# A change to a kernel

A Trainium2 kernel in raw Bass. Each change is traced through the code before it is run; then its result is given, and at the end why.

## The inputs

From the reference program:

~~~python
D_MODEL = 1024
BATCH = 1
SEQ = 1024
DEPTH = 1
HEAD_DIM = 64
N_HEADS = 8
N_KV_HEADS = 2
GQA_GROUP = N_HEADS // N_KV_HEADS
ATTN_WIDTH = N_HEADS * HEAD_DIM
KV_WIDTH = N_KV_HEADS * HEAD_DIM
POOL_WIDTH = D_MODEL // 2
POOL_WINDOWS = (2, 4, 8, 16)
N_POOL_GROUPS = len(POOL_WINDOWS)
POOL_GROUP_DIM = POOL_WIDTH // N_POOL_GROUPS
MAX_POOL_WINDOW = max(POOL_WINDOWS)
IN_WIDTH = ATTN_WIDTH + 2 * KV_WIDTH + POOL_WIDTH
MIX_WIDTH = ATTN_WIDTH + POOL_WIDTH
WINDOW = 128
BLOCK = 128
ROT_DIM = HEAD_DIM // 4
ROPE_THETA = 500000.0
D_FF = 4 * D_MODEL
N_MOD = 6
EPS = 1e-6
MAX_START = 1024
kernel_name = "hybrid_swa_sink_pool_adaln_block"
_drawn_inputs = setup_inputs
def setup_inputs(seed: int = 0) -> dict:
    key = jax.random.key(seed)
    ks = jax.random.split(key, 20)
    f32 = jnp.float32
    nrm = lambda k, shape, s: jax.random.normal(k, shape, f32) * s
    x = nrm(ks[0], (BATCH, SEQ, D_MODEL), 1.0)
    c = nrm(ks[1], (BATCH, D_MODEL), 1.0)
    start = jax.random.randint(ks[2], (BATCH, 1), 0, MAX_START, dtype=jnp.int32)
    positions = (start + jnp.arange(SEQ, dtype=jnp.int32)[None, :]).astype(jnp.int32)
    return {
        "x": x,
        "c": c,
        "positions": positions,
        "w_ada": nrm(ks[3], (DEPTH, D_MODEL, N_MOD * D_MODEL), 0.5 * D_MODEL ** -0.5),
        "b_ada": nrm(ks[4], (DEPTH, N_MOD * D_MODEL), 0.01),
        "norm1_g": 1.0 + nrm(ks[5], (DEPTH, D_MODEL), 0.05),
        "w_in": nrm(ks[6], (DEPTH, D_MODEL, IN_WIDTH), D_MODEL ** -0.5),
        "q_norm_g": 1.0 + nrm(ks[7], (DEPTH, HEAD_DIM), 0.05),
        "k_norm_g": 1.0 + nrm(ks[8], (DEPTH, HEAD_DIM), 0.05),
        "attn_sinks": nrm(ks[9], (DEPTH, N_HEADS), 0.5),
        "pool_w": nrm(ks[10], (DEPTH, N_POOL_GROUPS, POOL_GROUP_DIM, POOL_GROUP_DIM), POOL_GROUP_DIM ** -0.5),
        "pool_scale": 1.0 + nrm(ks[11], (DEPTH, POOL_WIDTH), 0.1),
        "w_o": nrm(ks[12], (DEPTH, MIX_WIDTH, D_MODEL), MIX_WIDTH ** -0.5),
        "norm2_g": 1.0 + nrm(ks[13], (DEPTH, D_MODEL), 0.05),
        "w_mlp_in": nrm(ks[14], (DEPTH, D_MODEL, D_FF), D_MODEL ** -0.5),
        "w_mlp_out": nrm(ks[15], (DEPTH, D_FF, D_MODEL), D_FF ** -0.5),
    }
def setup_inputs(seed=0):
    import zlib
    import numpy as np
    out = dict(_drawn_inputs(seed))
    spreads = {}
    factors = {'b_ada': 3.505,
     'norm1_g': 5.162,
     'q_norm_g': 8.0,
     'k_norm_g': 8.0,
     'attn_sinks': 200.0,
     'pool_scale': 2.726,
     'norm2_g': 7.256}
    for name, (base, spread) in spreads.items():
        noise = np.random.default_rng([zlib.crc32(name.encode()), seed]).standard_normal(out[name].shape)
        drawn = base * np.exp(spread * noise) if base else spread * noise
        out[name] = __import__('jax').numpy.asarray(drawn.astype(out[name].dtype))
    for name, factor in factors.items():
        out[name] = (out[name] * factor).astype(out[name].dtype)
    return out
~~~

## The kernel

This version passes the check below. Parts that the changes do not touch are left out, as marked.

~~~python
from contextlib import ExitStack
import concourse.bass as bass
import numpy as np
from concourse import mybir
P = 128
F32 = mybir.dt.float32
F32R = mybir.dt.float32r
BF16 = mybir.dt.bfloat16
I32 = mybir.dt.int32
ALU = mybir.AluOpType
ACT = mybir.ActivationFunctionType
AX_X = mybir.AxisListType.X
HEAD_DIM = 64
# ... lines 14 to 28 left out
def bcast(ap, axis, n):
    a = ap.unsqueeze(axis)
    shape = list(a.shape)
    shape[axis] = n
    return a.to_broadcast(shape)
def build(nc, x, c, positions, w_ada, b_ada, norm1_g, w_in, q_norm_g, k_norm_g, attn_sinks,
          pool_w, pool_scale, w_o, norm2_g, w_mlp_in, w_mlp_out, out):
    S, D = x.shape[1], x.shape[2]
    IN = w_in.shape[2]
    FF = w_mlp_in.shape[2]
    NH = attn_sinks.shape[1]
    PW = pool_scale.shape[1]
    AW = NH * HEAD_DIM
    KVW = (IN - AW - PW) // 2
    NKV = KVW // HEAD_DIM
    G = NH // NKV
    NP = pool_w.shape[1]
    NT = S // P
    KD = D // P
    NBLK = FF // FB
    NK = KD // 2
    HS = S // 2
    BAND = P + MAX_WINDOW
    NHD = NH + 2 * NKV
    QKV = AW + 2 * KVW
    SCALE = HEAD_DIM ** -0.5
# ... lines 55 to 62 left out
    with ExitStack() as ctx:
        def sem(name):
            return ctx.enter_context(nc.semaphore(name))
        def sb(name, shape, dt=F32):
            return ctx.enter_context(nc.sbuf_tensor(name, shape, dt))
        KB = 1024
        def over(name, shape, at, dt=F32):
            with ExitStack() as hold:
                if at:
                    hold.enter_context(nc.sbuf_tensor(name + "_below", [P, at // 4], F32))
                return hold.enter_context(nc.sbuf_tensor(name, shape, dt))
        ident = sb("ident", [P, P])
        ones = sb("ones", [P, P])
        small = sb("small", [P, 256])
        cols = sb("cols", [P, 72])
        a1, b1, a2, b2 = (small[:, 8 * j:8 * j + 8] for j in range(4))
        silu = small[:, 32:40]
        ctmp = small[:, 40:48]
        ssx = small[:, 48:56]
        rx = small[:, 56:64]
# ... lines 83 to 89 stand in the diff
        earg = small[:, 124:132]
        es = small[:, 132:140]
        den = small[:, 140:148]
# ... lines 93 to 98 stand in the diff
        acc = over("acc", [P, D], AT_ACC)
        with ExitStack() as mix_ctx:
            mix_ctx.enter_context(nc.sbuf_tensor("below_mix", [P, AT_R // 4], F32))
            def mb(name, shape, dt=F32):
                return mix_ctx.enter_context(nc.sbuf_tensor(name, shape, dt))
            wih = mb("w_in_hi", [P, KD, IN], F32R)
            wil = mb("w_in_lo", [P, KD, IN], F32R)
            xh = mb("xh", [P, 2, D])
            hTh = mb("hT_hi", [P, KD, P], F32R)
            hTl = mb("hT_lo", [P, KD, P], F32R)
            qkn = mb("qkn", [P, NHD, HEAD_DIM])
            squares = mb("squares", [P, D])
            qT = mb("qT", [P, NH, P], F32R)
            kT = mb("kT", [P, NKV, 2, 2, P], F32R)
            vv = mb("vv", [P, 4, NKV, 2, HEAD_DIM], F32R)
            pr = mb("probs", [P, NKV, G, 2 * P])
            pTh = mb("pT_hi", [P, NKV, 2, G, P], F32R)
# ... lines 116 to 122 left out
            gqk = mb("gqk", [P, 2, HEAD_DIM])
# ... lines 124 to 136 left out
        g2b = over("g2_rows", [P, D], AT_TOP)
# ... lines 138 to 153 left out
        yR = over("y_first", [P, 4, HS], AT_H + 32 * KB)
        yU = over("y_second", [P, 4, HS], AT_H + 40 * KB)
        xq = over("x2_quads", [P, 2, 4, HS], AT_H + 48 * KB)
        ytmp = over("y_temps", [P, 2, HS], AT_ACC)
# ... lines 158 to 160 left out
        psum = ctx.enter_context(nc.psum_tensor("psum", [P, 8, 512], F32))
        windows = psum[:, 1:3, 0:2 * BAND].rearrange("p b (g s) -> p b g s", s=BAND)
        def bank(j):
            return psum[:, j, :]
        def banks(j):
            return psum[:, j:j + 2, :].rearrange("p b n -> p (b n)")
# ... lines 167 to 177 left out
        place = {piece: n for n, piece in enumerate(stream)}
        assert EARLY % WIDE == RING and (len(stream) - EARLY) % RING == 0
# ... lines 180 to 186 stand in the diff
            if n < EARLY:
                return n % WIDE, n // WIDE + 1, n - WIDE
# ... lines 189 to 220 left out
        u_done, u_kept = sem("u_done"), sem("u_kept")
        band_done, pooled_kept, pout_done, pout_kept = sem("band_done"), sem("pooled_kept"), sem("pout_done"), sem("pout_kept")
# ... lines 223 to 229 stand in the diff
                                                       sem("den_ready"), sem("normed"))
        p_turned, pT_hi, pT_lo, pv_done, attn_kept = (sem("p_turned"), sem("pT_hi_ready"), sem("pT_lo_ready"),
# ... lines 232 to 251 left out
        step_done, tile_done = sem("step_done"), sem("tile_done")
        y_first, y_mixed = sem("y_first_kept"), sem("y_mixed")
        xq_in = [sem("xq_in0"), sem("xq_in1")]
        out_quad = [sem("out_quad0"), sem("out_quad1"), sem("out_quad2")]
        own = {e: sem(f"own_{e}") for e in ("act", "dve", "pool")}
# ... lines 257 to 262 stand in the diff
            return bank(7) if kv == 0 and i < NT - 2 else bank(0)
        def p_blocks(i, kv, blk=None):
# ... lines 265 to 270 stand in the diff
        HEAD_HI = ((0, "A11"), (0, "A12"), (0, "A21"), (0, "A22"), (1, "A11"), (1, "A21"), (1, "A12"), (1, "A22"))
        HEAD_SUMS = ((0, "C11"), (0, "C21"), (1, "C11"), (1, "C21"), "B12", (0, "C12"), (0, "C22"), (1, "C12"), (1, "C22"))
# ... lines 273 to 276 left out
        UP_NEXT = ("P1", "P5", "P6", "P2", "P7", "P4", "P3")
        MIX = ("U2", "U3", "C22", "C21", "C12", "S3", "S1", "S2", "S4")
        SQUARES = ("A22", "A12", "A21")
        W1_SUMS = ("S1", "S2", "S3", "S4")
        DOWN = ("P1", "P6", "P2", "P7", "P5", "P4", "P3")
        W2_LOADS = {"P1": ("B11",), "P6": ("B22", "B12", "B11"), "P2": ("B21",), "P7": (), "P5": ("B12", "B11"),
                    "P4": ("B11", "B21"), "P3": ("B22",)}
        STEPS = len(DOWN) * NBLK
        LAST = 4
        Y_STEPS = ([("U2", j) for j in range(4)] + [(n, j) for j in range(4) for n in ("Y11g", "Y11")]
                   + [("U3", j) for j in range(4)] + [(n, j) for j in range(4) for n in ("Y22s", "E", "Y22g", "Y22")]
# ... lines 288 to 332 left out
        def w2_summed_by(eng, n):
            if step_name(n) in ("P6", "P5", "P4", "P3"):
                eng.wait_ge(w2_summed, sum(step_name(m) in ("P6", "P5", "P4", "P3") for m in range(n + 1)))
# ... lines 336 to 341 left out
        class Chain:
            def __init__(self, eng, s, base=0):
                self.eng, self.s, self.n, self.base = eng, s, 0, base
            def step(self, ins):
                ins.then_inc(self.s, 1)
                self.n += 1
            def wait(self):
                self.eng.wait_ge(self.s, self.base + self.n)
# ... lines 350 to 405 left out
        def _(sp):
# ... lines 407 to 424 left out
            sp.dma_start(gqk[:, 0, :], q_norm_g.to_broadcast([P, HEAD_DIM])).then_inc(params_in, 16)
            sp.dma_start(gqk[:, 1, :], k_norm_g.to_broadcast([P, HEAD_DIM])).then_inc(params_in, 16)
            sp.dma_start(sink, attn_sinks.to_broadcast([P, NH])).then_inc(params_in, 16)
# ... lines 428 to 435 left out
            for n in range(place[("wo", 0)], len(stream)):
                kind, k = stream[n]
                if (kind, k) == ("wo", 4):
                    sp.wait_ge(kv_done, NT)
                    sp.dma_start(g1b[:, :], b_ada[:, G1 * D:G1 * D + D].to_broadcast([P, D])).then_inc(g1_in, 16)
# ... lines 441 to 454 left out
            def load_g2(k):
# ... lines 456 to 459 left out
                if k == KD:
                    sp.dma_start(g2in[:, :], b_ada[:, G2 * D:G2 * D + D].to_broadcast([P, D])).then_inc(g2_in, 16)
# ... lines 462 to 480 left out
            def load_step(n):
# ... lines 482 to 484 left out
                else:
                    sp.wait_ge(w1_lo if n < 2 else up_done, (7 * kept_count(NBLK - 2), 7 * kept_count(NBLK - 1), up_count(NBLK - 1, "P5"),
# ... lines 487 to 490 left out
                for j, quad in enumerate(W2_LOADS[name]):
                    i, h = int(quad[1]) - 1, int(quad[2]) - 1
                    sp.dma_start(raw2[s][:, 1 + j, :], w2[f, i, :, HS * h:HS * h + HS]).then_inc(raw2_in[s], 16)
            def load_x2(part, first, h):
                for j in range(4):
                    sp.dma_start(xq[:, part, j, :], x2_scr[first + j, :, HS * h:HS * h + HS]).then_inc(xq_in[part], 16)
            def store_out(part, first, h, name):
                for j in range(4):
                    sp.wait_ge(y_mixed, Y_COUNT[name, j])
                    sp.dma_start(out_rows[(first + j) * P:(first + j + 1) * P, HS * h:HS * h + HS],
                                 xq[:, part, j, :]).then_inc(out_quad[part], 16)
# ... lines 502 to 551 left out
            for j in range(4):
                sp.wait_ge(y_mixed, Y_COUNT["Y12", j])
                sp.dma_start(out_rows[j * P:(j + 1) * P, HS:D], yU[:, j, :]).then_inc(out_quad[2], 16)
# ... lines 555 to 558 left out
        def _(act):
            act.wait_ge(c_in, 16)
            nc.scalar.activation(ctmp, cin, ACT.Exp, scale=-1.0).then_inc(exp_c, 1)
# ... lines 562 to 565 left out
            def square_x(t):
# ... lines 567 to 569 left out
                nc.scalar.activation(junk, xh[:, t % 2, :], ACT.Square,
                                     accum_out=ssx[:, t:t + 1]).then_inc(x_squared, 1)
            def scale_x(t):
                act.wait_ge(x_root, t + 1)
                nc.scalar.activation(xh[:, t % 2, :], xh[:, t % 2, :], ACT.Copy,
                                     scale=rx[:, t:t + 1]).then_inc(x_scaled, 1)
# ... lines 576 to 616 left out
            def hi_pT(i, kv):
# ... lines 618 to 620 left out
                for blk in range(1 if i == 0 else 2):
                    nc.scalar.copy(pTh[:, kv, blk, :, :].rearrange("p h q -> p (h q)"), bank(4 + blk)).then_inc(pT_hi, 1)
# ... lines 623 to 630 left out
            def exps(i, kv):
                act.wait_ge(max_ready, 2 * i + kv + 1)
                w = P if i == 0 else 2 * P
# ... lines 634 to 640 stand in the diff
                if i >= 1:
                    act.wait_ge(scored, 2 * i)
                for e in range(2):
                    r = slice(64 * e, 64 * e + 64)
                    nc.scalar.copy(qT[r, :, :].rearrange("p (m e) q -> p m e q", e=2)[:, :, e, :],
                                   bank(1)[r, :].rearrange("p (m q) -> p m q", q=P))
                nc.scalar.copy(kT[:, :, 0, i % 2, :],
                               psum[:, 2, 0:NKV * P].rearrange("p (g n) -> p g n", g=NKV)).then_inc(qk_hi, 1)
            def keep_pout(i):
                act.wait_ge(pout_done, i + 1)
                nc.scalar.copy(slots[:, i, D - PW:D], bank(7)).then_inc(pout_kept, 1)
# ... lines 652 to 663 left out
            def keep_u(t):
# ... lines 665 to 667 left out
                nc.scalar.copy(usb[:, t % 2, :], bank(0)).then_inc(u_kept, 1)
            def square_q(t):
                act.wait_ge(q_done, t + 1)
                if t >= 1:
                    act.wait_ge(qk_sums, t)
                nc.scalar.activation(squares[:, 0:AW], bank(6), ACT.Square).then_inc(q_squared, 1)
            def square_kv(t):
# ... lines 675 to 677 left out
                nc.scalar.activation(squares[:, AW:AW + KVW], psum[:, 3, 0:KVW], ACT.Square).then_inc(kv_squared, 1)
            def hi_v(t):
                if t >= 4:
                    act.wait_ge(pv_done, 2 * (t - 2))
                nc.scalar.copy(vv[:, t % 4, :, 0, :],
                               psum[:, 3, KVW:2 * KVW].rearrange("p (g d) -> p g d", g=NKV)).then_inc(v_hi, 1)
# ... lines 684 to 743 left out
            def square_x2(i):
# ... lines 745 to 747 left out
                nc.scalar.activation(junk2, slots[:, i, :], ACT.Square,
                                     accum_out=ss2[:, i:i + 1]).then_inc(x2_squared, 1)
            def scale_x2(i):
                act.wait_ge(x2_root, i + 1)
                nc.scalar.activation(hx[:, :], slots[:, i, :], ACT.Copy, scale=r2[:, i:i + 1]).then_inc(x2_scaled, 1)
# ... lines 753 to 755 left out
            def make_h2_half(i):
                act.wait_ge(x2_turned, 2 * i + 2)
                for j in range(4):
                    k = NK + j
                    ins = nc.scalar.activation(h2F[:, i, 1, k, :], x2T_bank(i, 1)[:, j * P:(j + 1) * P], ACT.Identity,
                                               bias=b2[:, k:k + 1], scale=a2[:, k:k + 1])
# ... lines 762 to 776 left out
            def keep_head(b, c_):
# ... lines 778 to 784 left out
                nc.scalar.activation(act_quad(quad), bank(HEAD_BANK[b, c_]), ACT.Relu).then_inc(head_relu, 1)
# ... lines 786 to 844 left out
            def keep_first(b):
# ... lines 846 to 848 left out
                else:
                    act.wait_ge(up_mixed, mix_count(b - 1, "U3"))
                nc.scalar.copy(upt[:, 0, :], bank(4 * (b % 2))).then_inc(first_kept, 1)
            def keep_c11(b):
                act.wait_ge(up_done, up_count(b, "P2"))
                if b > HEAD:
                    act.wait_ge(c11_kept, kept_count(b - 1))
                nc.scalar.activation(upt[:, 1, :], bank(4 * (b % 2)), ACT.Relu).then_inc(c11_relu, 1)
# ... lines 857 to 870 left out
            def hi_step(n):
                raw2_landed(act, n)
                w2_summed_by(act, n)
                if n >= OPS2:
                    act.wait_ge(tile_done, 4 * (n - OPS2 + 1))
                else:
                    act.wait_ge(up_done, up_count(*((NBLK - 2, "P2"), (NBLK - 1, "P6"), (NBLK - 1, "P5"), (NBLK - 1, "P6"),
# ... lines 878 to 944 left out
            for n in range(5, STEPS):
                hi_step(n)
                if n == NBLK + 4:
                    for j in range(4):
                        act.wait_ge(tile_done, 4 * (NBLK - 1) + j + 1)
                        nc.scalar.copy(yR[:, j, :], bank(j)).then_inc(y_first, 1)
        @block.vector
        def _(dve):
# ... lines 953 to 957 left out
            own_d.wait()
            own_d.step(v.reciprocal(ctmp, ctmp))
            own_d.wait()
            own_d.step(v.tensor_tensor(silu, cin, ctmp, ALU.mult))
            own_d.wait()
            def add_piece(target_acc, piece, k, done):
                a = landed(dve, piece)
                if k == 0:
                    v.tensor_scalar(target_acc, a, silu[:, 0:1], None, ALU.mult).then_inc(done, 1)
                else:
                    v.scalar_tensor_tensor(out=target_acc, in0=a, scalar=silu[:, k:k + 1], in1=target_acc,
                                           op0=ALU.mult, op1=ALU.add).then_inc(done, 1)
            def angles():
# ... lines 971 to 977 left out
                own_d.wait()
                own_d.step(v.tensor_scalar(a1_, a0, float(1 / (2 * np.pi)), ROUND_MAGIC, ALU.mult, ALU.add))
                own_d.wait()
                own_d.step(v.tensor_scalar(a2_, a1_, -ROUND_MAGIC, None, ALU.add))
                own_d.wait()
                for part in (TWO_PI_1, TWO_PI_2, TWO_PI_3):
                    own_d.step(v.scalar_tensor_tensor(out=a0, in0=a2_, scalar=-part, in1=a0, op0=ALU.mult, op1=ALU.add))
                    own_d.wait()
                own_d.step(v.tensor_scalar(a0, a0, PI_LIMIT, -PI_LIMIT, ALU.min, ALU.max))
                own_d.wait()
                own_d.step(v.tensor_scalar(a3, a0, -1.0, None, ALU.mult))
                own_d.wait()
                own_d.step(v.tensor_tensor(a3, a3, a0, ALU.max))
                own_d.wait()
                v.tensor_scalar(a1_, a3, -1.0, float(np.pi / 2), ALU.mult, ALU.add).then_inc(angles_ready, 1)
            for n in range(2 * KD):
# ... lines 994 to 999 left out
                else:
                    a = landed(dve, ("sc1", KD - 1))
                    for h in range(2):
                        cut = slice(512 * h, 512 * h + 512)
                        v.scalar_tensor_tensor(out=acc_sc[:, cut], in0=a[:, cut], scalar=silu[:, KD - 1:KD],
                                               in1=acc_sc[:, cut], op0=ALU.mult, op1=ALU.add).then_inc(mod_summed, 1)
# ... lines 1006 to 1008 left out
                if n == KD + 2:
                    dve.wait_ge(rows_turned, 1)
                    v.tensor_copy(cols[:, :], psum[:, 4, 0:72]).then_inc(cols_ready, 1)
# ... lines 1012 to 1017 left out
            def scale_1(h):
# ... lines 1019 to 1021 left out
                own_d.wait()
                own_d.step(v.tensor_tensor(a1[:, c4], a1[:, c4],
                                           cols[:, 8 * SC1 + 4 * h:8 * SC1 + 4 * h + 4], ALU.add))
                own_d.wait()
                v.scalar_tensor_tensor(out=a1[:, c4], in0=a1[:, c4], scalar=1.0, in1=cols[:, 48 + 4 * h:52 + 4 * h],
                                       op0=ALU.add, op1=ALU.mult).then_inc(a1_ready, 1)
# ... lines 1028 to 1081 left out
            def maxes(i, kv):
# ... lines 1083 to 1088 left out
                elif kv == 0:
                    dve.wait_ge(mask_ready, 1)
                for h in range(G):
                    ins = v.tensor_tensor_reduce(out=pr[:, kv, h, 0:w], in0=banks(4)[:, 256 * h:256 * h + w],
                                                 in1=mask[:, m0:m0 + w], scale=1.0, scalar=-3e38, op0=ALU.add, op1=ALU.max,
# ... lines 1094 to 1101 stand in the diff
                g = slice(kv * G, kv * G + G)
                dve.wait_ge(exped, 2 * i + kv + 1)
                own_d.step(v.tensor_tensor(den[:, g], den[:, g], es[:, g], ALU.add))
                own_d.wait()
                if i >= 1:
                    dve.wait_ge(normed, 2 * (i - 1) + kv + 1)
                v.reciprocal(rden[:, g], den[:, g]).then_inc(den_ready, 1)
            def lo_qk(i):
                dve.wait_ge(qk_hi, i + 1)
                for e in range(2):
# ... lines 1112 to 1114 left out
                    v.tensor_tensor(lo, bank(1)[r, :].rearrange("p (m q) -> p m q", q=P), hi.bitcast(F32), ALU.subtract)
                v.tensor_tensor(kT[:, :, 1, i % 2, :], psum[:, 2, 0:NKV * P].rearrange("p (g n) -> p g n", g=NKV),
# ... lines 1117 to 1143 left out
            late_pieces = (range(0, 2), [], range(5, 8), range(8, 11), range(13, 15), range(16, 19), range(21, 23), [])
            def sum_qk(t):
                dve.wait_ge(q_squared, t + 1)
# ... lines 1147 to 1164 stand in the diff
                                vv[:, t % 4, :, 0, :].bitcast(F32), ALU.subtract).then_inc(v_lo, 1)
            dve.wait_ge(params_in, 16 * 5)
# ... lines 1167 to 1175 stand in the diff
            add_carry(0)
# ... lines 1177 to 1185 stand in the diff
                maxes(t - 2, 0)
                add_job_pieces(early_pieces[t])
                if t in (3, 5):
# ... lines 1189 to 1193 left out
                    own_d.wait()
                    if t == 5:
                        own_d.step(v.scalar_tensor_tensor(out=a2, in0=a2, scalar=1.0, in1=cols[:, 56:64],
                                                          op0=ALU.add, op1=ALU.mult))
                        own_d.wait()
# ... lines 1199 to 1205 left out
                else:
                    lo_qk(t - 1)
                    dens(t - 2, 1)
# ... lines 1209 to 1214 stand in the diff
                sum_qk(t)
                if t == NT - 1:
# ... lines 1217 to 1220 left out
                    lo_h(t + 1, 0)
                add_carry(t)
# ... lines 1223 to 1229 stand in the diff
                if t == 2:
                    add_job_pieces(late_pieces[2])
            def make_h2_half(i):
                dve.wait_ge(x2_turned, 2 * i + 1)
                for k in range(NK):
                    ins = v.tensor_scalar(h2F[:, i, 1, k, :], x2T_bank(i, 0)[:, k * P:(k + 1) * P],
                                          a2[:, k:k + 1], b2[:, k:k + 1], ALU.mult, ALU.add)
                ins.then_inc(h2_half[0], 1)
            def make_x2(i):
                dve.wait_ge(wo_used, 2 * i + 2)
                v.tensor_tensor(slots[:, i, :], banks(1 if i % 2 else 6), g1b[:, :], ALU.mult).then_inc(x2_gated, 1)
# ... lines 1241 to 1243 left out
            def add_g2(k):
# ... lines 1245 to 1249 left out
                if k == 0:
                    v.tensor_scalar(acc[:, :], g2in[:, :], silu[:, 0:1], None, ALU.mult).then_inc(job_summed, 1)
                else:
                    v.scalar_tensor_tensor(out=acc[:, :], in0=g2in[:, :], scalar=silu[:, k:k + 1], in1=acc[:, :],
                                           op0=ALU.mult, op1=ALU.add).then_inc(job_summed, 1)
# ... lines 1255 to 1297 left out
            def sum_pair(j):
# ... lines 1299 to 1307 left out
                own_d.wait()
# ... lines 1309 to 1313 left out
            def sum_fourth():
# ... lines 1315 to 1319 left out
                own_d.wait()
                v.tensor_tensor(t4, t4, f32(h2T[:, 0:NK, 1, NK:KD, :]), ALU.subtract).then_inc(t4_made, 1)
            def sum_third():
# ... lines 1323 to 1325 left out
                own_d.wait()
# ... lines 1327 to 1390 left out
            def mix_block(b):
                o = 4 * (b % 2)
                r1, u2, u3 = upt[:, 0, :], upt[:, 2, :], upt[:, 3, :]
                dve.wait_ge(up_done, up_count(b, "P6"))
# ... lines 1395 to 1397 left out
                v.tensor_tensor(u2, bank(o + 1), r1, ALU.add).then_inc(up_mixed, 1)
                if b == HEAD:
                    sum_head(1)
                dve.wait_ge(up_done, up_count(b, "P7"))
                v.tensor_tensor(u3, bank(o + 1), r1, ALU.add).then_inc(up_mixed, 1)
                stored(b, "A22")
                mixed(b, "U3")
                v.tensor_tensor(act_quad("A22"), bank(o + 2), u3, ALU.add).then_inc(up_mixed, 1)
                dve.wait_ge(up_done, up_count(b, "P4"))
                stored(b, "A12")
                v.tensor_tensor(act_quad("A12"), u3, bank(o + 3), ALU.subtract).then_inc(up_mixed, 1)
# ... lines 1409 to 1412 left out
                v.tensor_tensor(act_quad("S1"), bank(o + 2), u2, ALU.add).then_inc(up_mixed, 1)
# ... lines 1414 to 1428 left out
            def sum_step(n):
# ... lines 1430 to 1433 left out
                if name == "P3":
                    v.tensor_tensor(r[:, 1, :], r[:, 1, :], g2b[:, HS:D], ALU.mult).then_inc(w2_summed, 1)
                    return
                if name == "P6":
                    dve.wait_ge(up_done, 7 * kept_count(NBLK - 1))
                    own_d.step(v.tensor_tensor(chain[:, f, :], r[:, 1, :], r[:, 2, :], ALU.subtract))
                    own_d.wait()
                    v.tensor_tensor(r[:, 1, :], chain[:, f, :], r[:, 3, :], ALU.add).then_inc(w2_summed, 1)
                elif name == "P5":
                    v.tensor_tensor(r[:, 1, :], r[:, 1, :], r[:, 2, :], ALU.subtract).then_inc(w2_summed, 1)
                else:
                    own_d.step(v.tensor_tensor(r[:, 1, :], r[:, 1, :], chain[:, f, :], ALU.add))
                    own_d.wait()
                    v.tensor_tensor(r[:, 1, :], r[:, 1, :], r[:, 2, :], ALU.subtract).then_inc(w2_summed, 1)
            def lo_step(n):
                dve.wait_ge(op2_hi, n + 1)
                o, r = op2[n % OPS2], raw2[n % RAWS2]
                if step_name(n) == "P7":
                    v.tensor_tensor(o[:, 1, 0, :], r[:, 0, :], f32(o[:, 0, 0, :]), ALU.subtract)
                    v.tensor_tensor(o[:, 1, 1, :], chain[:, n % NBLK, :], f32(o[:, 0, 1, :]), ALU.subtract).then_inc(op2_lo_dve, 1)
                else:
# ... lines 1455 to 1491 stand in the diff
                if n + 2 < STEPS:
# ... lines 1493 to 1500 stand in the diff
                dve.wait_ge(xq_in[1], 128)
                y_done("Eg", j)
                v.tensor_tensor(yU[:, j, :], yU[:, j, :], xq[:, 1, j, :], ALU.add).then_inc(y_mixed, 1)
            for j in range(4):
                dve.wait_ge(tile_done, 4 * (STEPS - LAST) + LAST * (j + 1))
                y_done("Ex", j)
                v.tensor_tensor(yU[:, j, :], bank(j), yU[:, j, :], ALU.add).then_inc(y_mixed, 1)
        @block.gpsimd
        def _(pool):
            own_p = Chain(pool, own["pool"])
            g = nc.gpsimd
            own_p.step(g.memset(ident[:, :], 0.0))
            own_p.wait()
            g.affine_select(out=ident[:, :], in_=ident[:, :], compare_op=ALU.not_equal, fill=1.0, base=0,
                            pattern=[[-1, P]], channel_multiplier=1).then_inc(ident_made, 1)
            own_p.step(g.memset(mhalf, -0.5))
            pool.wait_ge(ident_made, 2)
            own_p.step(g.memset(mask[:, 0:2 * P], 0.0))
            own_p.wait()
# ... lines 1520 to 1523 left out
            own_p.wait()
            g.tensor_copy(mask[:, 2 * P:3 * P], mask[:, 0:P]).then_inc(mask_ready, 1)
            def band_of(i, cut, base):
# ... lines 1527 to 1529 left out
                own_p.wait()
                own_p.step(g.affine_select(out=cut, in_=cut, compare_op=ALU.is_ge, fill=0.0, base=w - 1 - base,
                                           pattern=[[-1, n]], channel_multiplier=1))
                own_p.wait()
# ... lines 1534 to 1538 left out
            own_p.wait()
            for i, w in enumerate(POOL_WINDOWS):
                for s in range(w - 1):
                    own_p.step(g.memset(band[:, i, s:s + 1], float(np.float32(1.0) / np.float32(s + 1))))
                own_p.wait()
                band_of(i, band[:, i, 0:P], 0)
                own_p.step(less_token(i, P))
                own_p.wait()
                own_p.step(g.memset(band[:, i, P:BAND], 1.0 / w))
                own_p.wait()
                band_of(i, band[:, i, P:BAND], P)
            own_p.step(g.tensor_copy(small[:, 200:201], small[:, 164:165]))
            pool.wait_ge(own["pool"], own_p.n)
            g.tensor_copy(small[:, 201:202], small[:, 164:165]).then_inc(consts_made, 1)
            def normalise(i, kv):
# ... lines 1554 to 1556 left out
                g.tensor_tensor(pr[:, kv, :, 0:w], pr[:, kv, :, 0:w], bcast(rden[:, r], 2, w), ALU.mult).then_inc(normed, 1)
            def root(dst, src, n, done):
                own_p.step(g.tensor_scalar(dst, src, 1.0 / n, EPS, ALU.mult, ALU.add))
                own_p.wait()
                g.tensor_tensor(dst, dst, mhalf[:, 0:dst.shape[1]], ALU.pow).then_inc(done, 1)
            def root_x(t):
                pool.wait_ge(x_squared, t + 1)
                root(rx[:, t:t + 1], ssx[:, t:t + 1], D, x_root)
# ... lines 1565 to 1570 left out
            for t in range(NT):
# ... lines 1572 to 1575 left out
                elif 3 <= t and t + 1 < NT:
                    root_x(t + 1)
                if t >= 2:
                    normalise(t - 2, 1)
# ... lines 1580 to 1595 stand in the diff
                for j in range(2):
                    own_p.step(g.tensor_tensor(rot[:, j, :, :, :], part, bcast(trig[:, t, 2 * j:2 * j + 2, :], 1, NHD),
                                               ALU.mult))
                own_p.wait()
                own_p.step(g.tensor_tensor(part[:, :, 0, :], rot[:, 0, :, 0, :], rot[:, 0, :, 1, :], ALU.subtract))
                g.tensor_tensor(part[:, :, 1, :], rot[:, 1, :, 0, :], rot[:, 1, :, 1, :], ALU.add).then_inc(qk_roped, 1)
                if t == 0:
                    pool.wait_ge(band_done, 1)
                    for i, w in enumerate(POOL_WINDOWS):
                        own_p.step(g.memset(band[:, i, 0:w], 1.0 / w))
                        own_p.wait()
                        band_of(i, band[:, i, 0:w], 0)
                        if i + 1 < NP:
                            own_p.step(less_token(i, w))
                            own_p.wait()
# ... lines 1611 to 1685 left out
        def _(pe):
# ... lines 1687 to 1754 left out
            def project_u(t):
# ... lines 1756 to 1759 left out
                project(bank(0), QKV, IN, t, u=True).then_inc(u_done, 1)
# ... lines 1761 to 1774 left out
            def turn_qk(i):
                pe.wait_ge(qk_roped, i + 1)
# ... lines 1777 to 1800 left out
            tr(psum[:, 4, 0:72], rows[0:72, :], 72).then_inc(rows_turned, 1)
# ... lines 1802 to 1809 left out
            for h in range(2):
                pe.wait_ge(mod_summed, 2 * KD + h)
                turn_sums(bank(2 + h), acc_sc[:, 512 * h:512 * h + 512]).then_inc(sc1_turned, 1)
# ... lines 1813 to 1815 left out
            project(bank(6), 0, AW, 0).then_inc(q_done, 1)
            project(psum[:, 3, 0:2 * KVW], AW, QKV, 0).then_inc(kv_done, 1)
# ... lines 1818 to 1824 stand in the diff
            project(psum[:, 3, 0:2 * KVW], AW, QKV, 1).then_inc(kv_done, 1)
            turn_qk(0)
# ... lines 1827 to 1830 left out
            for t in range(2, NT):
# ... lines 1832 to 1840 left out
                if t == 2:
                    pe.wait_ge(carry_kept, 2)
# ... lines 1843 to 1849 stand in the diff
                        pe.wait_ge(h_half[h], 4)
                    turn_qk(1)
                elif t + 1 < NT:
# ... lines 1853 to 1856 left out
                project(psum[:, 3, 0:2 * KVW], AW, QKV, t).then_inc(kv_done, 1)
# ... lines 1858 to 1866 left out
            def project_out(i, k):
                pair = 1 if i % 2 else 6
                if k == 0:
                    if i >= 2:
                        pe.wait_ge(x2_gated, i - 1)
# ... lines 1872 to 1878 stand in the diff
                if k % 4 == 0:
                    pe.wait_ge(mix_lo, 2 * i + k // 4 + 1)
                for n in range(2):
                    ins = three(bank(pair + n), mTh[:, k, :], mTl[:, k, :], woh[:, k, 512 * n:512 * n + 512],
# ... lines 1883 to 1888 left out
            def turn_x2(i, h):
# ... lines 1890 to 1893 left out
                elif h == 1:
# ... lines 1895 to 1959 left out
            def up_product(b, name):
# ... lines 1961 to 1973 left out
                else:
                    pe.wait_ge(up_mixed, mix_count(b - 2, {"P6": "U3", "P5": "C12", "P4": "C21"}[name]))
                if b == HEAD and name in ("P5", "P6", "P7", "P4"):
                    pe.wait_ge(t_lo, {"P5": 1, "P4": 2, "P6": 3, "P7": 4}[name])
# ... lines 1978 to 2023 left out
            for b in range(HEAD, NBLK):
                for name in UP_NEXT:
                    up_product(b, name)
                    n = b - HEAD - KD - 1
                    if n in (0, 1) and name == "P6":
# ... lines 2029 to 2031 left out
                        mm(bank(at), ones[:, :], acc[:, HS * n:HS * n + HS], start=True, stop=True).then_inc(mod_turned, 1)
            def down_tile(n, j):
                name, p, f = step_name(n), n // NBLK, n % NBLK
                first = 4 * (p % 2)
# ... lines 2036 to 2038 left out
                if f == 0:
# ... lines 2040 to 2045 left out
                    elif name == "P2":
                        pe.wait_ge(y_first, j + 1)
                    else:
                        pe.wait_ge(y_mixed, Y_COUNT[{"P7": "U2", "P5": "Y11g", "P4": "U3", "P3": "E"}[name], j])
                cut = slice(j * P, (j + 1) * P)
                three(bank(first + j), o[:, 0, 0, cut], o[:, 1, 0, cut], o[:, 0, 1, :], o[:, 1, 1, :],
                      fresh and f == 0, f == NBLK - 1, not fresh).then_inc(tile_done, 1)
# ... lines 2053 to 2074 left out
~~~

## The check

Each version is built for the chip and then run in the instruction-level simulator with its race detector on. The run must end, and the outputs must be finite and agree with the reference within bounds. A version can fail by a data race, a semaphore race, a deadlock, NaN or inf, wrong values, a read of memory that it has not written, or a refusal by the build. The simulator fills memory that was never written with NaN and refuses most reads of bytes that still belong to an earlier tile.

## Change 1, to the kernel above

~~~diff
--- before.py
+++ after.py
@@ -83,7 +83,7 @@
         ss2 = small[:, 64:72]
         r2 = small[:, 72:80]
         ssq = small[:, 80:90]
-        rq = small[:, 90:100]
+        rqs = small[:, 204:234]
         sink = small[:, 100:108]
         nsink = small[:, 108:116]
         negm = small[:, 116:124]
@@ -93,6 +93,7 @@
         rden = small[:, 148:156]
         mx = small[:, 156:164]
         mhalf = small[:, 164:174]
+        mr = small[:, 90:98]
         AT_SLOTS, AT_RAW, AT_ACC, AT_R, AT_H, AT_TOP = 0, 32 * KB, 48 * KB, 52 * KB, 132 * KB, 196 * KB
         slots = over("slots", [P, NT, D], AT_SLOTS)
         raw = over("raw", [P, RING, 1024], AT_RAW)
@@ -180,7 +181,7 @@
         EARLY_USE = EARLY // WIDE + 1
         MLP_USE = EARLY_USE + (len(stream) - 4 - EARLY) // RING
         WO_POOL, WO_DVE = (0, 5, 6), (1, 2, 3, 4, 7)
-        JOB_LOADS = (6, 0, 6, 3, 4, 4, 1, 0)
+        JOB_LOADS = (4, 2, 6, 3, 4, 4, 1, 0)
         adaln_jobs = ("sh2", "sc2", "g1", "g2")
         mod_of = {"sh1": SH1, "sc1": SC1, "g1": G1, "sh2": SH2, "sc2": SC2, "g2": G2}
         def buffer_of(n):
@@ -223,7 +224,7 @@
         carry_added, carry_kept = sem("carry_added"), sem("carry_kept")
         q_done, kv_done = sem("q_done"), sem("kv_done")
         q_squared, kv_squared, qk_sums, qk_root = sem("q_squared"), sem("kv_squared"), sem("qk_sums"), sem("qk_root")
-        q_normed, k_normed, qk_roped = sem("q_normed"), sem("k_normed"), sem("qk_roped")
+        q_gained, k_normed, qk_roped = sem("q_gained"), sem("k_normed"), sem("qk_roped")
         qk_turned, qk_hi, qk_lo = sem("qk_turned"), sem("qk_hi"), sem("qk_lo")
         v_hi, v_lo = sem("v_hi"), sem("v_lo")
         scored, max_ready, exped, den_ready, normed = (sem("scored"), sem("max_ready"), sem("exped"),
@@ -257,6 +258,8 @@
         block = ctx.enter_context(nc.Block())
         def hT(t):
             return (hT1[:, 0, :, :], hT1[:, 1, :, :]) if t == 1 else (hTh, hTl)
+        def rq(t):
+            return rqs[:, NHD_ROOTS * (t % 3):NHD_ROOTS * (t % 3) + NHD_ROOTS]
         def xT_banks(t):
             return banks({0: 6, 1: 4, 2: 4}.get(t, 1))
         def attn_bank(i, kv):
@@ -265,6 +268,7 @@
             if blk is None:
                 blk = 0 if i == 0 else 1
             return (kv if i == 0 else 2 * (2 * i + kv) - 2) + blk + 1
+        NHD_ROOTS = NH + NKV
         QUADS = ("A11", "A22", "A12", "S1", "S3", "S2", "S4")
         QUAD_OF = {"P1": "A11", "P2": "A12", "P3": "S4", "P4": "A22", "P5": "S1", "P6": "S2", "P7": "S3"}
         HEAD = 2
@@ -634,7 +638,7 @@
                 for h in range(G):
                     hh = kv * G + h
                     nc.scalar.activation(pr[:, kv, h, 0:w], pr[:, kv, h, 0:w], ACT.Exp,
-                                         bias=negm[:, hh:hh + 1], scale=SCALE, accum_out=den[:, hh:hh + 1])
+                                         bias=negm[:, hh:hh + 1], scale=rq(i)[:, hh:hh + 1], accum_out=den[:, hh:hh + 1])
                 nc.scalar.activation(es[:, kv * G:kv * G + G], earg[:, kv * G:kv * G + G], ACT.Exp).then_inc(exped, 1)
             def hi_qk(i):
                 act.wait_ge(qk_turned, i + 1)
@@ -1094,8 +1098,10 @@
                                                  accum_out=mx[:, kv * G + h:kv * G + h + 1])
                 own_d.step(ins)
                 own_d.wait()
-                own_d.step(v.scalar_tensor_tensor(out=negm[:, g], in0=mx[:, g], scalar=-SCALE, in1=nsink[:, g],
-                                                  op0=ALU.mult, op1=ALU.min))
+                own_d.step(v.scalar_tensor_tensor(out=mr[:, g], in0=mx[:, g], scalar=-1.0, in1=rq(i)[:, g],
+                                                  op0=ALU.mult, op1=ALU.mult))
+                own_d.wait()
+                own_d.step(v.tensor_tensor(negm[:, g], mr[:, g], nsink[:, g], ALU.min))
                 own_d.wait()
                 v.tensor_tensor(earg[:, g], sink[:, g], negm[:, g], ALU.add).then_inc(max_ready, 1)
             def dens(i, kv):
@@ -1147,18 +1153,20 @@
                 dve.wait_ge(kv_squared, t + 1)
                 v.tensor_reduce(ssq, squares[:, 0:AW + KVW]
                                 .rearrange("p (h d) -> p h d", d=HEAD_DIM), AX_X, ALU.add).then_inc(qk_sums, 1)
-            def norm_q(t):
-                dve.wait_ge(qk_root, t + 1)
+            def gain_q(t):
+                dve.wait_ge(q_done, t + 1)
                 if t >= 1:
                     dve.wait_ge(qk_turned, t)
                 v.tensor_tensor(qkn[:, 0:NH, :], bank(6).rearrange("p (h d) -> p h d", d=HEAD_DIM),
-                                bcast(rq[:, 0:NH], 2, HEAD_DIM), ALU.mult).then_inc(q_normed, 1)
+                                bcast(gqk[:, 0, :], 1, NH), ALU.mult).then_inc(q_gained, 1)
             def norm_k(t):
                 dve.wait_ge(v_hi, t + 1)
+                dve.wait_ge(qk_root, t + 1)
                 for e in range(NKV):
-                    ins = v.tensor_scalar(qkn[:, NH + 2 * e:NH + 2 * e + 2, :],
-                                          bcast(psum[:, 3, HEAD_DIM * e:HEAD_DIM * (e + 1)], 1, 2),
-                                          rq[:, NH + e:NH + e + 1], None, ALU.mult)
+                    ins = v.scalar_tensor_tensor(out=qkn[:, NH + 2 * e:NH + 2 * e + 2, :],
+                                                 in0=bcast(psum[:, 3, HEAD_DIM * e:HEAD_DIM * (e + 1)], 1, 2),
+                                                 scalar=rq(t)[:, NH + e:NH + e + 1], in1=bcast(gqk[:, 1, :], 1, 2),
+                                                 op0=ALU.mult, op1=ALU.mult)
                 ins.then_inc(k_normed, 1)
                 v.tensor_tensor(vv[:, t % 4, :, 1, :],
                                 psum[:, 3, KVW:2 * KVW].rearrange("p (g d) -> p g d", g=NKV),
@@ -1167,9 +1175,11 @@
             own_d.step(v.tensor_scalar(nsink, sink, -1.0, None, ALU.mult))
             v.tensor_tensor(poolw[:, :, :].rearrange("p g d -> p (g d)"),
                             poolw[:, :, :].rearrange("p g d -> p (g d)"), scale_row, ALU.mult).then_inc(poolw_ready, 1)
+            own_d.step(v.tensor_scalar(gqk[:, 0, :], gqk[:, 0, :], SCALE, None, ALU.mult))
+            own_d.wait()
+            gain_q(0)
             sum_qk(0)
             angles()
-            norm_q(0)
             norm_k(0)
             make_h(2, 0)
             make_h(2, 1)
@@ -1177,9 +1187,9 @@
             lo_h(2, 0)
             lo_h(2, 1)
             add_job_pieces(late_pieces[0])
+            gain_q(1)
             sum_qk(1)
             lo_qk(0)
-            norm_q(1)
             norm_k(1)
             add_carry(1)
             for t in range(2, NT):
@@ -1209,6 +1219,7 @@
                     add_job_pieces(late_pieces[t])
                 if 3 <= t and t + 1 < NT:
                     make_h(t + 1, 0)
+                gain_q(t)
                 lo_pT(t - 2, 0)
                 if 3 <= t and t + 1 < NT:
                     make_h(t + 1, 1)
@@ -1223,7 +1234,6 @@
                 if t + 1 < NT:
                     lo_h(t + 1, 1)
                 add_attn(t - 2, 1)
-                norm_q(t)
                 if t == NT - 1:
                     lo_wo(1)
                 norm_k(t)
@@ -1455,37 +1465,36 @@
                     v.tensor_tensor(o[:, 1, :, :], r[:, 0:2, :], f32(o[:, 0, :, :]), ALU.subtract).then_inc(op2_lo_dve, 1)
             def y_done(name, j):
                 dve.wait_ge(y_mixed, Y_COUNT[name, j])
-            def gather(n):
+            def gather(n, j):
                 name, first = DOWN[n], 4 * (n % 2)
-                for j in range(4):
-                    dve.wait_ge(tile_done, 4 * (NBLK * (n + 1) - 1) + j + 1)
-                    o, t = bank(first + j), ytmp[:, j % 2, :]
-                    if name == "P6":
-                        dve.wait_ge(y_first, j + 1)
-                        v.tensor_tensor(yU[:, j, :], o, yR[:, j, :], ALU.add).then_inc(y_mixed, 1)
-                    elif name == "P2":
-                        v.tensor_tensor(t, o, g2b[:, 0:HS], ALU.mult).then_inc(y_mixed, 1)
-                        dve.wait_ge(xq_in[0], 64)
-                        y_done("Y11g", j)
-                        v.tensor_tensor(xq[:, 0, j, :], t, xq[:, 0, j, :], ALU.add).then_inc(y_mixed, 1)
-                    elif name == "P7":
-                        v.tensor_tensor(yR[:, j, :], o, yR[:, j, :], ALU.add).then_inc(y_mixed, 1)
-                    elif name == "P5":
-                        y_done("U3", j)
-                        v.tensor_tensor(t, o, yR[:, j, :], ALU.add).then_inc(y_mixed, 1)
-                        v.tensor_tensor(yU[:, j, :], o, yU[:, j, :], ALU.add).then_inc(y_mixed, 1)
-                        y_done("Y22s", j)
-                        v.tensor_tensor(t, t, g2b[:, HS:D], ALU.mult).then_inc(y_mixed, 1)
-                        dve.wait_ge(xq_in[1], 64)
-                        y_done("Y22g", j)
-                        v.tensor_tensor(xq[:, 1, j, :], t, xq[:, 1, j, :], ALU.add).then_inc(y_mixed, 1)
-                    elif name == "P4":
-                        v.tensor_tensor(t, yR[:, j, :], o, ALU.subtract).then_inc(y_mixed, 1)
-                        y_done("Y21s", j)
-                        v.tensor_tensor(t, t, g2b[:, 0:HS], ALU.mult).then_inc(y_mixed, 1)
-                        dve.wait_ge(xq_in[0], 128)
-                        y_done("Y21g", j)
-                        v.tensor_tensor(xq[:, 0, j, :], t, xq[:, 0, j, :], ALU.add).then_inc(y_mixed, 1)
+                dve.wait_ge(tile_done, 4 * (NBLK * (n + 1) - 1) + j + 1)
+                o, t = bank(first + j), ytmp[:, j % 2, :]
+                if name == "P6":
+                    dve.wait_ge(y_first, j + 1)
+                    v.tensor_tensor(yU[:, j, :], o, yR[:, j, :], ALU.add).then_inc(y_mixed, 1)
+                elif name == "P2":
+                    v.tensor_tensor(t, o, g2b[:, 0:HS], ALU.mult).then_inc(y_mixed, 1)
+                    dve.wait_ge(xq_in[0], 64)
+                    y_done("Y11g", j)
+                    v.tensor_tensor(xq[:, 0, j, :], t, xq[:, 0, j, :], ALU.add).then_inc(y_mixed, 1)
+                elif name == "P7":
+                    v.tensor_tensor(yR[:, j, :], o, yR[:, j, :], ALU.add).then_inc(y_mixed, 1)
+                elif name == "P5":
+                    y_done("U3", j)
+                    v.tensor_tensor(t, o, yR[:, j, :], ALU.add).then_inc(y_mixed, 1)
+                    v.tensor_tensor(yU[:, j, :], o, yU[:, j, :], ALU.add).then_inc(y_mixed, 1)
+                    y_done("Y22s", j)
+                    v.tensor_tensor(t, t, g2b[:, HS:D], ALU.mult).then_inc(y_mixed, 1)
+                    dve.wait_ge(xq_in[1], 64)
+                    y_done("Y22g", j)
+                    v.tensor_tensor(xq[:, 1, j, :], t, xq[:, 1, j, :], ALU.add).then_inc(y_mixed, 1)
+                elif name == "P4":
+                    v.tensor_tensor(t, yR[:, j, :], o, ALU.subtract).then_inc(y_mixed, 1)
+                    y_done("Y21s", j)
+                    v.tensor_tensor(t, t, g2b[:, 0:HS], ALU.mult).then_inc(y_mixed, 1)
+                    dve.wait_ge(xq_in[0], 128)
+                    y_done("Y21g", j)
+                    v.tensor_tensor(xq[:, 0, j, :], t, xq[:, 0, j, :], ALU.add).then_inc(y_mixed, 1)
             for b in range(HEAD, NBLK):
                 mix_block(b)
             for n in range(STEPS):
@@ -1493,8 +1502,8 @@
                     sum_step(n + 2)
                 if n > 1 and n not in POOL_STEPS:
                     lo_step(n)
-                if n % NBLK == 4 and n > NBLK + 4:
-                    gather(n // NBLK - 1)
+                if n >= 2 * NBLK and n % NBLK in (4, 6, 8, 10):
+                    gather(n // NBLK - 1, n % NBLK // 2 - 2)
             for j in range(4):
                 y_done("E", j)
                 v.tensor_tensor(yU[:, j, :], yU[:, j, :], g2b[:, HS:D], ALU.mult).then_inc(y_mixed, 1)
@@ -1580,16 +1589,13 @@
                 pool.wait_ge(qk_sums, t + 1)
                 if t >= 1:
                     pool.wait_ge(k_normed, t)
-                root(rq, ssq, HEAD_DIM, qk_root)
+                root(rq(t), ssq, HEAD_DIM, qk_root)
                 if t == 0:
                     root_x(2)
                     pool.wait_ge(params_in, 16 * 5)
                 if t == NT - 1:
                     lo_wo(0)
                 pool.wait_ge(k_normed, t + 1)
-                own_p.step(g.tensor_tensor(qkn[:, 0:NH, :], qkn[:, 0:NH, :], bcast(gqk[:, 0, :], 1, NH), ALU.mult))
-                own_p.step(g.tensor_tensor(qkn[:, NH:NHD, :], qkn[:, NH:NHD, :], bcast(gqk[:, 1, :], 1, 2 * NKV), ALU.mult))
-                own_p.wait()
                 if t == 0:
                     pool.wait_ge(trig_ready, 4)
                 part = qkn[:, :, 0:ROT_DIM].rearrange("p h (a f) -> p h a f", a=2)
@@ -1818,7 +1824,8 @@
             project_u(1)
             pool_windows(0)
             turn_x(2)
-            pe.wait_ge(q_normed, 1)
+            pe.wait_ge(q_gained, 1)
+            pe.wait_ge(q_squared, 1)
             project(bank(6), 0, AW, 1).then_inc(q_done, 1)
             pool_out(0)
             pe.wait_ge(v_lo, 1)
@@ -1843,7 +1850,8 @@
                     turn_x(3)
                 else:
                     turn_qk(t - 1)
-                pe.wait_ge(q_normed, t)
+                pe.wait_ge(q_gained, t)
+                pe.wait_ge(q_squared, t)
                 project(bank(6), 0, AW, t).then_inc(q_done, 1)
                 if t == 2:
                     for h in range(2):
@@ -1872,7 +1880,8 @@
                     elif i == 1:
                         pe.wait_ge(mod_taken, 4)
                     else:
-                        pe.wait_ge(q_normed, NT)
+                        pe.wait_ge(q_gained, NT)
+                        pe.wait_ge(q_squared, NT)
                         pe.wait_ge(pout_kept, NT)
                 if i == 0:
                     wo_lo_made(pe, k)
~~~

### Trace

1. The diff, hunk by hunk.
- `rq` at `small` columns 90:100 becomes `rqs` at 204:234. `mr` takes 90:98.
- `JOB_LOADS` starts (4, 2, ...) instead of (6, 0, ...).
- Semaphore `q_normed` becomes `q_gained`.
- `rq(t)` is a slice of 10 columns at slot t % 3, and `NHD_ROOTS = NH + NKV`.
- `exps` scales by `rq(i)[:, hh:hh + 1]` instead of `SCALE`.
- `maxes` computes `mr = -mx * rq(i)`, then `negm = min(mr, nsink)`.
- `norm_q` becomes `gain_q`, from bank 6 to `qkn[:, 0:NH]` times the gain, with no wait on `qk_root`.
- `norm_k` gains that wait and multiplies in the k gain.
- `gqk[:, 0, :]` is scaled once, and `gain_q` calls move earlier.
- `gather` takes one j, called at n % NBLK in (4, 6, 8, 10).
- Pool writes `rq(t)` and drops two gain multiplies and one `own_p.wait()`.
- PE waits on `q_gained` and `q_squared` at three places.

2. Space and slots. 3 slots × 10 columns fill 204:234 exactly, inside 256. The printed neighbours are 164:174 and 200:202, and neither overlaps. `mr` lies in freed columns, below `sink` at 100. Any unprinted alias of `small` cannot be checked.

3. Is `rq(t)` written before it is read? The last instruction of `root` increments `qk_root`. `norm_k(t)` runs `dve.wait_ge(qk_root, t + 1)`, and `maxes(t-2, 0)` runs two trips later on the same engine. ACT reads it after `act.wait_ge(max_ready, 2 * i + kv + 1)`, which follows that DVE read. Those waits form a chain.

4. Can slot reuse hurt? At t = 3 Pool overwrites slot 0, which belongs to tile 0. Before it, Pool calls `normalise(1, 1)`. Its own waits are left out, but it multiplies by `rden`, whose producer signals `den_ready` after `dve.wait_ge(exped, 2 * i + kv + 1)`. That is `exped` 4, past both exps of tile 0. At t = 7, tile 4 is behind `exped` 12 in the same way. The slots hold, assuming the usual `den_ready` wait.

5. `ssq` reuse: the old `norm_q` held `sum_qk(t+1)` behind `qk_root`. That wait now sits in `norm_k(t)`, which still precedes `sum_qk(t+1)`.

6. Arithmetic. Scores are now (q·g·SCALE)·k_normed, with rotation linear per row. Multiplying by the q root inside exp restores the old logits. The root is positive, so the max commutes with it, and the mask stays large and negative under a factor near 1. The second block of `negm` has `own_d.wait()` between `mr` and its reader. Values agree.

7. Operand legality. `norm_k` has one PSUM tensor input (bank 3), one SBUF tensor and a pointer scalar. All start at partition 0. `gain_q` has one PSUM and one SBUF input. The Trainium skill's PSUM page allows VectorE one tensor input from PSUM, so both are legal.

8. Gain readiness. `dve.wait_ge(params_in, 16 * 5)` precedes the in-place scaling, and `own_d.wait()` precedes `gain_q(0)`. Pool no longer reads `gqk`.

9. The removed Pool block: its `own_p.wait()` ordered the gains before rotation. Rotation now reads `qkn` after `pool.wait_ge(k_normed, t + 1)`, and `gain_q(t)` is earlier than `norm_k(t)` on the FIFO VectorE queue. For `rot` reuse, `k_normed` t+1 lies behind `gain_q(t)`, which waited for `qk_turned` t, hence `qk_roped` t. Ordered.

10. Deadlock at the start? PE waits `q_gained` 1 and `q_squared` 1, projects q(1), runs kv(1) after `v_lo` 1, then `turn_qk(0)`. DVE reaches `gain_q(1)` after `norm_k(0)`, and there needs `q_done` 2 and `qk_turned` 1. The second needs `qk_roped` 1, fed by `norm_k(0)`. No cycle in the printed lines. At t = 2 PE projects q(2) before `turn_qk(1)`, which waits for `h_half` 4; the t == 2 DVE branch is left out. At a middle trip, t = 4, PE runs `turn_qk(3)` and q(4) before kv(4). The position of the probability turns is left out.

11. `gather`. Down quads are 128 rows each with two row halves per block, which gives FB = 256, NBLK = 16, STEPS = 112. n = 36, 38, 40, 42 give `gather(1, 0..3)`, and the last phase, n = 100..106, gives `gather(5, 0..3)`. The `y_mixed` order is unchanged, so `Y_COUNT` holds. Whether the SP stores sit where they would block a needed load is in left-out lines. `JOB_LOADS` still sums to 24; its users are left out.

12. Bank 6 readers. ACT runs `act.wait_ge(q_done, t + 1)`, for t ≥ 1 also `qk_sums` t, then `ACT.Square` of `bank(6)`. DVE runs `dve.wait_ge(q_done, t + 1)`, for t ≥ 1 also `qk_turned` t, then `tensor_tensor` of `bank(6)`. Does anything order the two? The old `norm_q` waited on `qk_root`, behind `qk_sums`, behind `q_squared`, so DVE came second. That chain is gone. `sum_qk(t)` waits `q_squared` only after `gain_q(t)`, and ACT does not wait `q_gained` in `square_q`.

13. Does PE close it? Its waits for `q_gained` and `q_squared` protect the next write of bank 6 from both readers, but do not separate the readers. At t = 0, `q_done` = 1 can release both. Both cover all 128 partitions of the same 512 columns. At t = 7 both hang on `q_done` 8 in the same way, `qk_turned` 7 being an older event.

14. Is a pair of reads harmless? As data it is: neither writes. The Trainium skill's PSUM page says ScalarE and VectorE reads of one bank and quadrant at once also collide, returning wrong data with an error. Elsewhere the printed code keeps such readers apart: `norm_k` waits `v_hi` before touching bank 3, and `lo_qk` waits `qk_hi`. Whether the simulator's detector counts two reads is not shown.

15. Weighing. Slots, arithmetic, operands and the gather order close. The schedule risks in steps 10 and 11 rest on unseen lines. The one printed fault is the unordered pair of reads of bank 6, present from tile 0. The forecast is a PSUM bank conflict between `square_q` and `gain_q`, with real doubt because both only read; if reads are not counted, the version would likely pass.

Verdict before the run: it fails with a data race (chance of passing: 46 in 100).

### Result

The version failed with a data race.

~~~text
PsumBankConflict: PSUM bank conflict (core 0): DVE READ(psum) and the earlier Activation READ(psum) both use PSUM bank 6, partitions 0-31, and nothing orders them: the earlier instruction is Activation instruction #36 and engine DVE is only synchronized with Activation instructions through #33.
Prior Instruction I-1127 : ACT Activation wait:S[q_done]>=1 out=[dt.float32@squares_set:[[1024, 128], [1, 512]]] in=[dt.float32@psum_set+3072:[[4096, 128], [1, 512]], 0, 1, 0] func=ActivationFunctionType.Square  update:S[q_squared]++1
Current Instruction I-2963 : DVE TensorTensor wait:S[q_done]>=1 out=[dt.float32@qkn_set:[[768, 128], [1, 512]]] in=[dt.float32@psum_set+3072:[[4096, 128], [1, 512]], dt.float32@gqk_set:[[128, 128], [0, 8], [1, 64]]] op=AluOpType.mult  update:S[q_gained]++1
~~~

## Trying a fix

Steps 12 and 13 found it: Activation #36, `square_q(0)`, and VectorE's `gain_q(0)` both read bank 6 on `S[q_done]>=1`, while VectorE knows Activation only through #33. A repair needs `gain_q(t)` behind `q_squared` t + 1, at a place where `sum_qk(t)` demands that count anyway.

~~~diff
--- before.py
+++ after.py
@@ -1155,5 +1155,5 @@
                                 .rearrange("p (h d) -> p h d", d=HEAD_DIM), AX_X, ALU.add).then_inc(qk_sums, 1)
             def gain_q(t):
-                dve.wait_ge(q_done, t + 1)
+                dve.wait_ge(q_squared, t + 1)
                 if t >= 1:
                     dve.wait_ge(qk_turned, t)
@@ -1220,8 +1220,8 @@
                 if 3 <= t and t + 1 < NT:
                     make_h(t + 1, 0)
-                gain_q(t)
                 lo_pT(t - 2, 0)
                 if 3 <= t and t + 1 < NT:
                     make_h(t + 1, 1)
+                gain_q(t)
                 sum_qk(t)
                 if t == NT - 1:
~~~

`q_squared` t + 1 follows the square, which itself waited for `q_done`, so the two reads of bank 6 are ordered. Each `gain_q` now stands directly before the `sum_qk` that already waited for this count, so ScalarE need not wait for later VectorE work. In the loop `qk_turned` t precedes the kv projection that `sum_qk(t)` needs. The open risk is a second fault in the left-out stores around `gather` or users of `JOB_LOADS`. Chance of passing: 73 in 100.

The patched version passed the check.

The run confirms, in the simulator (the patched version was not run on a chip), that bank 6's two reads are now ordered; the fault is cured. The wait does that. Moving the loop's `gain_q(t)` behind `lo_pT(t - 2, 0)` and `make_h(t + 1, 1)` gives up part of the change's earlier call, a step against deadlock that no run tested alone. The try's "needs" is too strong as a rule, since either order of the two reads would keep them apart, but a wait for `q_gained` t + 1 in `square_q(t)` with nothing else moved would deadlock in this kernel.

## Why change 1 failed

The rule that decides is the one in the Trainium skill's PSUM page: two engines may not access one bank and quadrant together, reads included. Before the change, `norm_q(t)` was protected twice: by its wait on `qk_root`, and by its place after `sum_qk(t)`. The change dropped both. On a chip, overlapping reads could raise the collision error and give wrong values (this kernel was not run there).

The trace in hindsight. The forecast was right, and by the real cause. Step 12 decided it, and step 13 correctly saw that the PE waits order only the next write. In the patched version `q_gained` implies `q_squared`, so the three added `pe.wait_ge(q_squared, ...)` lines are redundant.

Step 6 is false in "a factor near 1". With `norm1_g` scaled by 5.162 and `w_in` drawn at `D_MODEL ** -0.5`, q has an rms of roughly 5, so its root is about 0.2. The mask's value is not printed; the patched version keeps this arithmetic.

The result settles step 14's doubt: the detector counts two reads. The pass of the patched version closes, for the simulator, the left-out lines in steps 10 and 11, where the 256 for FB was inferred; for step 10 it does so with `gain_q(t)` at its later place in the loop.

To carry over. When a PSUM access is moved or loses a wait, check whether its old place or that wait was also what kept it apart from another engine's access to the same bank and quadrant; two reads on different engines need an order too.
